# A change to a kernel

A Trainium2 kernel in raw Bass. Each change is traced through the code before it is run; then its result is given, and at the end why.

## The inputs

From the reference program:

~~~python
D_MODEL = 1024
BATCH = 1
SEQ = 256
DEPTH = 2
CHUNK = 64
N_A_LAYERS = DEPTH // 2
N_B_LAYERS = DEPTH - N_A_LAYERS
MIX_WIDTH = D_MODEL
MEM_TOKENS = 256
MEM_HEADS = 4
MEM_WIDTH = D_MODEL // 4
MEM_HEAD_DIM = MEM_WIDTH // MEM_HEADS
A_WIDTH = MIX_WIDTH - MEM_WIDTH
A_HEADS = 4
A_HEAD_DIM = A_WIDTH // A_HEADS
A_CONV = 4
B_HEAD_DIM = 64
B_HEADS = A_WIDTH // B_HEAD_DIM
B_WIDTH = B_HEADS * B_HEAD_DIM
BAND_CHUNKS = 9
BAND = BAND_CHUNKS * CHUNK
KV_PAD = BAND - CHUNK
MAX_REL = 128
REL_SIZE = MAX_REL + CHUNK
D_FF = ((8 * D_MODEL // 3 + 127) // 128) * 128
FFN_CONV = 3
A_IN = 4 * A_WIDTH + 2 * A_HEADS + MEM_WIDTH
B_IN = B_WIDTH + MEM_WIDTH
EPS = 1e-6
D_FF_2 = 2816
N_NORMS = 6
HEAD_DIM = 64
CONV_CH = 512
CONV_K = 31
SWA_HQ = 8
SWA_HKV = 2
SWA_G = SWA_HQ // SWA_HKV
WINDOW = 128
BLK = 128
FOX_H = 16
AB_IN = 2 * CONV_CH + SWA_HQ * HEAD_DIM + 2 * SWA_HKV * HEAD_DIM
AB_OUT = CONV_CH + SWA_HQ * HEAD_DIM
FOX_IN = 3 * FOX_H * HEAD_DIM + FOX_H
NEG = -1e30
def setup_inputs(seed=0):
    out = dict(first_inputs(seed))
    for name, value in second_inputs(seed + 1).items():
        if name != "x":
            out[name + "_2"] = value
    return out
def setup_inputs(seed=0):
    import zlib
    import numpy as np
    out = dict(_drawn_inputs(seed))
    spreads = {}
    factors = {'a_conv_b': 5.126, 'ffn_conv_b': 3.146, 'conv_ln_b_2': 3.628}
    for name, (base, spread) in spreads.items():
        noise = np.random.default_rng([zlib.crc32(name.encode()), seed]).standard_normal(out[name].shape)
        drawn = base * np.exp(spread * noise) if base else spread * noise
        out[name] = __import__('jax').numpy.asarray(drawn.astype(out[name].dtype))
    for name, factor in factors.items():
        out[name] = (out[name] * factor).astype(out[name].dtype)
    return out
~~~

## The kernel

This version passes the check below. Parts that the changes do not touch are left out, as marked.

~~~python
from contextlib import ExitStack
import concourse.bass as bass
from concourse import mybir
F32 = mybir.dt.float32
F32R = mybir.dt.float32r
BF16 = mybir.dt.bfloat16
ALU = mybir.AluOpType
ACT = mybir.ActivationFunctionType
AXX = mybir.AxisListType.X
P = 128
D = 1024
NCH = D // P
SEQ = 256
# ... lines 14 to 16 left out
SLOTW = NCH * COLS
# ... lines 18 to 23 left out
A_DH = A_WIDTH // A_HEADS
A_CONV = 4
ACH = A_WIDTH // P
VA = A_DH + 1
DH = 64
# ... lines 29 to 32 left out
MEM_HEADS = 4
# ... lines 34 to 81 left out
PAIRS = {"a_mem": pairs("mem0", MEM_HEADS, 6),
         "band": pairs("band", B_HEADS, 0) + pairs("mem1", MEM_HEADS, 6),
         "swa": pairs("swa", SWA_HQ, 4),
         "fox": pairs("fox", FOX_H, 0)}
PAIR0 = {"a_mem": 0, "band": 2, "swa": 10, "fox": 14}
def width(kind):
    return 512 if kind.startswith("mem") else CAUSAL
def cuts(kind):
    return [(0, 256), (256, 512)] if kind.startswith("mem") else [(0, P), (P, CAUSAL)]
def build(nc, x, mem, norm_mix_g, norm_ffn_g, a_w_in, a_gate_b, a_conv_w, a_conv_b, a_head_g, a_w_out,
# ... lines 92 to 96 left out
    with ctx:
# ... lines 98 to 104 left out
        xT = sb("xT", [P, NCH, SEQ])
        act_hi = sb("act_hi", [P, NCH, SEQ], F32R)
        act_lo = sb("act_lo", [P, NCH, SEQ], F32R)
        nrm = sb("nrm", [P, NCH, SEQ])
# ... lines 109 to 138 left out
        gw = sb("gw", [P, NCH, FOX_H])
        gw_hi = sb("gw_hi", [P, NCH, FOX_H], F32R)
        gw_lo = sb("gw_lo", [P, NCH, FOX_H], F32R)
# ... lines 142 to 149 left out
        small = sb("small", [P, 2, 12])
# ... lines 151 to 156 left out
        relb = aux[:, :].rearrange("p (h k) -> p h k", h=B_HEADS)
        PADW = CONV_K - 1 + SEQ
        apad = aux[:, 0:CCH * PADW].rearrange("p (c t) -> p c t", c=CCH)
        cv = aux[:, CCH * PADW:CCH * PADW + CCH * SEQ].rearrange("p (c t) -> p c t", c=CCH)
        csg = aux[:, CCH * (PADW + SEQ):CCH * (PADW + 2 * SEQ)].rearrange("p (c t) -> p c t", c=CCH)
        prow = aux[:, 0:PARAM_TILES * P].rearrange("p (n q) -> p n q", n=PARAM_TILES)
        pool_prod = work[:, 2048 + SEQ:2048 + 2 * SEQ]
        kswap = work[:, 2048:2048 + SEQ]
        hg = qk[:, 0:NCH, :]
        out_rows = qk[:, 8:16, :].rearrange("p (b c) t -> p b (c t)", b=NTB)
        s_sb = nrm[:, :, :].rearrange("p (g c) t -> p g (c t)", g=2)
        pt_sb = work[:, 0:2048].rearrange("p (g n) -> p g n", g=2)
        DIAG_QK = 11 * SEQ // P
        diag_qk = qk[:, 5:16, :].rearrange("p c (a q) -> p (c a) q", a=2)
        diag_aux = aux[:, CCH * (PADW + 2 * SEQ):CCH * (PADW + 2 * SEQ) + (CONV_K - DIAG_QK) * P].rearrange(
            "p (n q) -> p n q", q=P)
        def diag(j):
            return diag_qk[:, j, :] if j < DIAG_QK else diag_aux[:, j - DIAG_QK, :]
        vaug = vals[:, 0:NTB * A_HEADS * VA].rearrange("p (b h e) -> p b h e", b=NTB, h=A_HEADS)
        vtok = vals[:, :].rearrange("p (b f) -> p b f", b=NTB)
# ... lines 177 to 182 stand in the diff
        w_used = sem("w_used")
        evac_act = sem("evac_act")
        evac_dve = sem("evac_dve")
        ident_ready = sem("ident_ready")
        prow_clear = sem("prow_clear")
        params_in = sem("params_in")
        tokens_in = [sem("mem_in"), sem("x_in")]
        small_in = sem("small_in")
        gw_in = sem("gw_in")
        consts = sem("consts")
        vec_const = sem("vec_const")
        in_t = sem("in_t")
        mem_hi = sem("mem_hi")
        mem_lo = sem("mem_lo")
        par_ready = sem("par_ready")
        x_ready = sem("x_ready")
        sq_done = sem("sq_done")
        stat = sem("stat")
        sq_sum = sem("sq_sum")
        rstd_ready = sem("rstd_ready")
# ... lines 203 to 206 left out
        hg_done = sem("hg_done")
# ... lines 208 to 225 left out
        h_exp = sem("h_exp")
        h_p = sem("h_p")
        h_pt = sem("h_pt")
        h_ptc = sem("h_ptc")
        h_o = sem("h_o")
        h_ohi = sem("h_ohi")
        h_olo = sem("h_olo")
# ... lines 233 to 311 left out
        def _(sp):
            def load(base, src, i=0):
# ... lines 314 to 316 left out
                dst = raw[:, r, :].rearrange("p (c n) -> p c n", c=src.shape[1])
                sp.dma_start(dst, src).then_inc(raw_landed[r], 16)
# ... lines 319 to 333 left out
            def even(n, start=0, step=COLS):
                return [start + step * j for j in range(n)]
            sp.dma_start(qk[:, 0:8, :].rearrange("p (b c) t -> p b (c t)", b=NTB),
                         mem[0].rearrange("(b p) d -> p b d", p=P)).then_inc(tokens_in[0], 16)
# ... lines 338 to 348 left out
            sp.wait_ge(x_ready, 2 * NCH)
# ... lines 350 to 379 left out
        def _(pool):
# ... lines 381 to 400 left out
            nc.gpsimd.affine_select(out=turn8[:, :], in_=turn8[:, :], compare_op=ALU.not_equal, fill=DH ** 0.5,
# ... lines 402 to 417 left out
            for h in range(A_HEADS):
                pool.wait_ge(ml_e, h + 1)
                ev = s_sb[:, h % 2, 0:CAUSAL].rearrange("p (a k) -> p a k", a=3)[:, 0:3:2, :]
# ... lines 421 to 423 left out
            for half in (0, 2):
                v = relb[CHUNK:P, :, half * P + CHUNK:(half + 1) * P]
                ins = nc.gpsimd.memset(v, NEG)
            ins.then_inc(vec_const, 1)
            pool.wait_ge(x_ready, 4 * NCH)
            nc.gpsimd.memset(apad[:, :, 0:CONV_K - 1], 0.0).then_inc(vec_const, 1)
            def alibi(n):
                if n >= 2:
                    pool.wait_ge(h_max, PAIR0["swa"] + n - 1)
                for half in range(2):
                    slope = 2.0 ** (-8.0 * (2 * n + half + 1) / SWA_HQ)
                    nc.gpsimd.tensor_scalar(swab[:, n % 2, half * CAUSAL:(half + 1) * CAUSAL], dist[:, :],
                                            -slope * DH ** 0.5, None, ALU.mult).then_inc(swab_ready, 1)
# ... lines 437 to 441 left out
            for j in range(CONV_K):
                src = apad[:, c, j:j + SEQ]
                if j == 0:
                    nc.gpsimd.tensor_scalar(cv[:, c, :], src, cols(C_CW, c), cols(C_CB, c), ALU.mult, ALU.add).then_inc(cv_pool, 1)
                    continue
                pool.wait_ge(cv_pool, j)
                nc.gpsimd.tensor_scalar(pool_prod, src, cols(C_CW, CCH * j + c), None, ALU.mult).then_inc(cv_prod, 1)
# ... lines 449 to 453 left out
        def _(act):
            def split_hi(base, i=0):
# ... lines 456 to 461 left out
                nc.scalar.copy(w_hi[:, r, :], raw[:, r, :]).then_inc(hi_done, 1)
# ... lines 463 to 465 left out
            def apply_hi(a, col, u, free):
                if free:
                    act.wait_ge(w_used, free)
                for c in range(NCH):
                    act.wait_ge(x_ready, NCH * u + c + 1)
                    nc.scalar.activation(act_hi[:, c, :], xT[:, c, :], ACT.Copy, scale=cols(col, c)).then_inc(act_hi_done, 1)
# ... lines 472 to 474 left out
            def post_squares(j, last, f):
# ... lines 476 to 478 left out
                nc.scalar.activation(nrm[:, 2 * j:2 * j + 2, :], acc[j][:, :], ACT.Square).then_inc(sq_done, 2)
            def final_squares(u):
                for j in range(4):
                    act.wait_ge(x_ready, NCH * u + 2 * j + 2)
                    nc.scalar.activation(nrm[:, 2 * j:2 * j + 2, :], xT[:, 2 * j:2 * j + 2, :], ACT.Square).then_inc(sq_done, 2)
            def ffn(f, conv, n):
# ... lines 485 to 502 left out
                def up_hi(s):
                    act.wait_ge(ff_hid, STEPS * f + s + 1)
                    nc.scalar.copy(hid_hi[:, :, :], hid[:, :, :]).then_inc(ff_hi, 1)
# ... lines 506 to 516 left out
                    one(i)
                if alone:
                    one(STEPS - 1)
            def projection(first, n, take=None, after=None, ahead=()):
                for t in range(first, first + n):
                    if t - first not in ahead:
                        split_hi(t + 2)
                    if take:
                        take(t, t - first)
                    if after and t - first in after:
                        after[t - first]()
            def out_projection(first):
                for j in range(4):
                    split_hi(first + j + 2)
                    post_squares(j, first + 3, None)
            def exps(phase, n):
                kind, h, _ = PAIRS[phase][n]
                g = PAIR0[phase] + n
                sm = small[:, g % 2, :]
                act.wait_ge(h_max, g + 1)
# ... lines 537 to 543 stand in the diff
                                                   bias=sm[:, c:c + 1], scale=DH ** -0.5, accum_out=sm[:, 4 + c:5 + c])
                if kind == "swa":
                    ins = nc.scalar.activation(sm[:, 8:12], sm[:, 8:12], ACT.Exp)
                ins.then_inc(h_exp, 1)
            def pt_copy(phase, n):
                kind, _, _ = PAIRS[phase][n]
                g, w = PAIR0[phase] + n, width(kind)
                act.wait_ge(h_pt, g + 1)
# ... lines 552 to 562 stand in the diff
                    if 1 <= n <= last:
                        pt_copy(phase, n - 1)
                    if n < last:
                        exps(phase, n)
                    if n >= 2:
                        o_hi(phase, n - 2)
            def log_sigmoid(n, k):
                act.wait_ge(gates_z, n)
                nc.scalar.activation(lf_sb[:, :, 0:k], za_sb[:, :, 0:k], ACT.Exp, scale=-1.0).then_inc(gates_e, 1)
                act.wait_ge(gates_e, 2 * n - 1)
                nc.scalar.activation(za_sb[:, :, 0:k], lf_sb[:, :, 0:k], ACT.Ln, bias=1.0).then_inc(gates_e, 1)
            rows = [(norm_mix_g, 0, 0, 16), (norm_ffn_g, 0, 16, 16), (kv_norm_g, 0, 32, 8), (final_g, 0, 40, 8),
                    (a_conv_w, 0, 48, 48), (a_conv_b, 0, 96, 12), (a_head_g, 0, 108, 6),
                    (norm_g_2, 1, 0, 96), (conv_ln_g_2, 1, 96, 4), (conv_ln_b_2, 1, 100, 4),
                    (ffn_conv_w[0], 2, 0, 66), (ffn_conv_b[0], 2, 66, 22),
                    (ffn_conv_w[1], 3, 0, 66), (ffn_conv_b[1], 3, 66, 22),
                    (conv_w_2, 4, 0, 124), (conv_b_2, 4, 124, 4)]
            act.wait_ge(prow_clear, 1)
            for src, tile, at, n in rows:
                dims = "abc"[:len(src.shape) - 1]
                v = src.rearrange(f"{' '.join(dims)} (r q) -> ({' '.join(dims)} r) q", q=P) if dims else \
                    src.rearrange("(r q) -> r q", q=P)
                act.dma_start(prow[at:at + n, tile, :], v).then_inc(params_in, 16)
            for j in range(4):
                act.wait_ge(in_t, j + 1)
                nc.scalar.copy(act_hi[:, 2 * j:2 * j + 2, :], acc[j][:, :]).then_inc(mem_hi, 1)
# ... lines 589 to 592 left out
            nc.scalar.copy(gw_hi[:, :, 0:8], gw[:, :, 0:8]).then_inc(gw_split, 1)
# ... lines 594 to 620 left out
            for h in range(A_HEADS):
                act.wait_ge(ml_x, h + 1)
                nc.scalar.activation(s_sb[:, h % 2, 0:CAUSAL], p_sb[:, h % 2, 0:CAUSAL], ACT.Exp).then_inc(ml_e, 1)
            for h in range(A_HEADS):
# ... lines 625 to 627 left out
                for b in range(NTB):
                    ins = nc.scalar.activation(work[:, 2048 + b * SEQ:2048 + b * SEQ + A_DH], hm[:, b, h * A_DH:(h + 1) * A_DH], ACT.Square,
                                               accum_out=small[:, 0, 2 * h + b:2 * h + b + 1])
                ins.then_inc(ml_ss, 1)
            act.wait_ge(ml_ss, A_HEADS)
            nc.scalar.activation(small[:, 1, 0:8], small[:, 0, 0:8], ACT.Sqrt, bias=eps[:, :], scale=1.0 / A_DH).then_inc(ml_std, 1)
            for c in range(ACH):
                act.wait_ge(ml_y, c + 1)
                nc.scalar.copy(act_hi[:, c, :], nrm[:, c, :]).then_inc(ml_yhi, 1)
            attention("a_mem")
# ... lines 638 to 647 left out
            attention("band")
# ... lines 649 to 677 left out
            nc.scalar.activation(cv[:, PE_CHUNK, :], acc[0][:, 0:SEQ], ACT.Identity, bias=cols(C_CB, PE_CHUNK)).then_inc(cv_pe_out, 1)
            attention("swa")
# ... lines 680 to 684 left out
            for c in range(CCH):
# ... lines 686 to 689 left out
                nc.scalar.copy(act_hi[:, c, :], nrm[:, c, :]).then_inc(cv_hi, 1)
# ... lines 691 to 698 left out
            squares()
            ffn(4, False, 11)
            post(12, T_FOX - 1, 4)
            apply_hi(9, C_NG2 + 64, 9, T_FOX)
            split_hi(T_FOX + 1)
            act.wait_ge(gw_in, 32)
            nc.scalar.copy(gw_hi[:, :, :], gw[:, :, :]).then_inc(gw_split, 1)
            squares()
            projection(T_FOX, 12, None, {0: lambda: deviation(13), 2: lambda: log_sigmoid(2, FOX_H)})
            attention("fox")
            out_projection(T_FOXOUT)
            deviation(14)
            apply_hi(10, C_NG2 + 80, 10, T_FOXOUT + 4)
            squares()
            ffn(5, False, 15)
            post(16, SLOTS - 1, 5)
            for b in range(NTB):
                for q in range(2):
                    act.wait_ge(out_t, 2 * b + q + 1)
                    nc.scalar.copy(out_rows[:, b, 512 * q:512 * (q + 1)], acc[2 * b + q][:, :]).then_inc(out_sb, 1)
# ... lines 719 to 724 stand in the diff
                dve.wait_ge(dve_step, chain[0])
            def split_lo(base, i=0):
                if isinstance(i, int) and base + RING * i >= SLOTS:
                    return
                r = base % RING
                dve.wait_ge(hi_done, base + RING * i + 1)
                nc.vector.tensor_tensor(w_lo[:, r, :], raw[:, r, :], w_hi[:, r, :], ALU.subtract).then_inc(lo_done, 1)
            def deviation(n):
                dve.wait_ge(std_done, n + 1)
                nc.vector.reciprocal(rstd[:, :], rstd[:, :]).then_inc(rstd_ready, 1)
                dve.wait_ge(rstd_ready, n + 1)
            def part(a, col, c):
                dve.wait_ge(act_hi_done, NCH * a + c + 1)
                nc.vector.scalar_tensor_tensor(out=act_lo[:, c, :], in0=xT[:, c, :], scalar=cols(col, c), in1=act_hi[:, c, :],
                                               op0=ALU.mult, op1=ALU.subtract).then_inc(act_lo_done, 1)
            def parts_of(a, col):
                for c in range(NCH):
                    part(a, col, c)
            def sum_squares(n):
                dve.wait_ge(sq_done, NCH * (n + 1))
                step(nc.vector.tensor_tensor(nrm[:, 0:4, :], nrm[:, 0:4, :], nrm[:, 4:8, :], ALU.add))
                nc.vector.tensor_tensor(nrm[:, 0:2, :], nrm[:, 0:2, :], nrm[:, 2:4, :], ALU.add).then_inc(sq_sum, 1)
            def residual(j, last, f):
                bank_ready(dve, last, j, f)
                xs = xT[:, 2 * j:2 * j + 2, :].rearrange("p c t -> p (c t)")
                nc.vector.tensor_tensor(xs, acc[j][:, :], xs, ALU.add).then_inc(x_ready, 2)
            def weigh_output(n, j, col):
                dve.wait_ge(sq_done, NCH * n + 2 * j + 2)
# ... lines 753 to 759 stand in the diff
                    h2, xs = hg[:, 2 * j:2 * j + 2, :], xT[:, 2 * j:2 * j + 2, :]
                    step(nc.vector.tensor_tensor(h2, h2, rstd2, ALU.mult))
                    nc.vector.scalar_tensor_tensor(out=xs, in0=h2, scalar=factor, in1=xs, op0=ALU.mult,
                                                   op1=ALU.add).then_inc(x_ready, 2)
            def ffn_post(n, col):
                for j in range(4):
                    weigh_output(n, j, col)
                post(n, 0.5)
            def ffn(f, conv, n):
                t0 = FFN_AT[f]
                def gate(t, s, i=0):
                    split_lo(t + 2, i)
                    if isinstance(s, int) and s == 0:
                        deviation(n)
                    elif conv:
                        dve.wait_ge(ff_conv, STEPS * f + s)
                    else:
                        dve.wait_ge(ff_act, STEPS * f + s)
                    dve.wait_ge(w_used, t + RING * i + 1)
                    nc.vector.tensor_tensor(gate_acc[:, :, :], pj[t % RING][:, :].rearrange("p (j t) -> p j t", j=2), rstd2,
# ... lines 780 to 820 left out
            def projection(first, n, take=None, after=None, before=None):
                for t in range(first, first + n):
                    split_lo(t + 2)
                    if before and t - first in before:
                        before[t - first]()
                    if take:
                        dve.wait_ge(w_used, t + 1)
                        take(t, t - first)
                    if after and t - first in after:
                        after[t - first]()
            def halves(t):
                return pj[t % RING][:, :].rearrange("p (a n) -> p a n", a=2)
            def features_out(dst):
                def take(t, j):
                    nc.vector.tensor_tensor(dst(j), halves(t), rstd2, ALU.mult).then_inc(evac_dve, 1)
                return take
            def tokens_out(dst):
                def take(t, j):
                    for b in range(NTB):
                        ins = nc.vector.tensor_scalar(dst(j)[:, b, :], halves(t)[:, b, :], rtok[:, b:b + 1], None, ALU.mult)
                    ins.then_inc(evac_dve, 1)
                return take
            def token_rstd(n):
                dve.wait_ge(tok_ps, n)
                nc.vector.tensor_copy(rtok[:, :], st[:, SEQ:SEQ + NTB]).then_inc(tok_ready, 1)
                dve.wait_ge(tok_ready, n)
# ... lines 847 to 853 stand in the diff
                if kind.startswith("mem"):
                    step(nc.vector.tensor_reduce(sm[:, 0:4], ps[:, :].rearrange("p (a k) -> p a k", a=4), AXX, ALU.max))
                elif kind == "band":
                    for b, (lo, hi) in enumerate(cuts(kind)):
                        ins = nc.vector.tensor_reduce(sm[:, b:4:2], ps[:, :].rearrange("p (a k) -> p a k", a=2)[:, :, lo:hi],
                                                      AXX, ALU.max)
                    step(ins)
                else:
                    if kind == "swa":
                        dve.wait_ge(swab_ready, 2 * n + 2)
                    for half in range(2):
                        bias = swab[:, n % 2, half * CAUSAL:(half + 1) * CAUSAL] if kind == "swa" else causal[:, :]
                        for b, (lo, hi) in enumerate(cuts(kind)):
                            c = 2 * half + b
                            ins = nc.vector.tensor_tensor_reduce(ss[:, half * 512 + lo:half * 512 + hi],
                                                                 ps[:, half * 512 + lo:half * 512 + hi], bias[:, lo:hi],
                                                                 1.0, NEG, ALU.add, ALU.max, sm[:, c:c + 1])
                    step(ins)
                if kind == "swa":
                    sk = sink8[:, h:h + 2].rearrange("p (a b) -> p a b", b=1).to_broadcast([P, 2, 2])
                    sk1 = sink[:, h:h + 2].rearrange("p (a b) -> p a b", b=1).to_broadcast([P, 2, 2])
                    m4 = sm[:, 0:4].rearrange("p (a b) -> p a b", a=2)
                    step(nc.vector.tensor_tensor(m4, m4, sk, ALU.max))
                    step(nc.vector.tensor_scalar(sm[:, 0:4], sm[:, 0:4], -DH ** -0.5, None, ALU.mult))
                    nc.vector.tensor_tensor(sm[:, 8:12].rearrange("p (a b) -> p a b", a=2), m4, sk1, ALU.add).then_inc(h_max, 1)
                else:
                    nc.vector.tensor_scalar(sm[:, 0:4], sm[:, 0:4], -DH ** -0.5, None, ALU.mult).then_inc(h_max, 1)
            def probs(phase, n):
                kind, _, _ = PAIRS[phase][n]
                g = PAIR0[phase] + n
                sm = small[:, g % 2, :]
                dve.wait_ge(h_exp, g + 1)
                if kind == "swa":
                    step(nc.vector.tensor_tensor(sm[:, 4:8], sm[:, 4:8], sm[:, 8:12], ALU.add))
                step(nc.vector.reciprocal(sm[:, 4:8], sm[:, 4:8]))
                for half in range(2):
                    for b, (lo, hi) in enumerate(cuts(kind)):
                        p = p_sb[:, g % 2, half * 512 + lo:half * 512 + hi]
                        ins = nc.vector.tensor_scalar(p, p, sm[:, 4 + 2 * half + b:5 + 2 * half + b], None, ALU.mult)
                ins.then_inc(h_p, 1)
# ... lines 894 to 910 stand in the diff
                dve.wait_ge(gates_ps, n)
                width = zcol + k
                for b in range(NTB):
                    ins = nc.vector.scalar_tensor_tensor(out=z_sb[:, b, 0:width], in0=st[:, b * width:(b + 1) * width],
                                                         scalar=rtok[:, b:b + 1], in1=bias, op0=ALU.mult, op1=ALU.add)
                step(ins)
                zk = z_sb[:, :, zcol:width]
                nc.vector.scalar_tensor_tensor(out=za_sb[:, :, 0:k], in0=zk, scalar=-1.0, in1=zk, op0=ALU.mult,
                                               op1=ALU.max).then_inc(gates_z, 1)
                dve.wait_ge(gates_e, 2 * n)
                nc.vector.scalar_tensor_tensor(out=lf_sb[:, :, 0:k], in0=z_sb[:, :, zcol:width], scalar=0.0,
                                               in1=za_sb[:, :, 0:k], op0=ALU.min, op1=ALU.subtract).then_inc(gates_lf, 1)
            for j in range(4):
                dve.wait_ge(mem_hi, j + 1)
                nc.vector.tensor_tensor(act_lo[:, 2 * j:2 * j + 2, :], acc[j][:, :].rearrange("p (c t) -> p c t", c=2),
                                        act_hi[:, 2 * j:2 * j + 2, :], ALU.subtract).then_inc(mem_lo, 1)
            split_lo(0)
            split_lo(1)
            def take_mem(t, j):
                dst = mv[:, j // 2, :, :] if j % 2 else mk[:, j // 2, :, :]
                nc.vector.tensor_copy(dst, pj[t % RING][:, :].rearrange("p (a n) -> p a n", a=2)).then_inc(evac_dve, 1)
            def take_x():
                for j in range(4):
                    dve.wait_ge(in_t, 5 + j)
                    nc.vector.tensor_copy(xT[:, 2 * j:2 * j + 2, :], acc[j][:, :].rearrange("p (c t) -> p c t", c=2)).then_inc(x_ready, 2)
            def take_params():
# ... lines 937 to 939 left out
                nc.vector.tensor_copy(par[:, 512:640], acc[0][:, 0:P]).then_inc(par_ready, 1)
            projection(T_MEM, 4, take_mem, {0: take_x, 1: take_params})
            dve.wait_ge(small_in, 64)
            nc.vector.tensor_scalar(sink8[:, :], sink[:, :], DH ** 0.5, None, ALU.mult)
# ... lines 944 to 951 left out
            def take_qk(t, j):
# ... lines 953 to 960 left out
                for back in (1, 2, 3):
# ... lines 962 to 966 left out
                    if back < 3:
                        step(ins)
# ... lines 969 to 993 left out
            def a_running():
                dve.wait_ge(gates_t, 1)
                step(nc.vector.tensor_scalar(cum[:, 0, P:], st[0:A_HEADS, SEQ:2 * SEQ], 0.0, None, ALU.max))
                for k in range(8):
                    s, d, back = k % 2, (k + 1) % 2, 1 << k
                    step(nc.vector.tensor_tensor(cum[:, d, P:], cum[:, s, P:], cum[:, s, P - back:P + SEQ - back], ALU.max))
# ... lines 1000 to 1017 left out
            def weigh(h):
# ... lines 1019 to 1022 left out
                nc.vector.scalar_tensor_tensor(out=pt_sb[:, h % 2, 0:CAUSAL], in0=acc[h % 2][:, 0:CAUSAL], scalar=A_DH ** -0.5,
                                               in1=s_sb[:, h % 2, 0:CAUSAL], op0=ALU.mult, op1=ALU.mult).then_inc(ml_p, 1)
            def divide(h):
                dve.wait_ge(ml_num, h + 1)
                num = acc[2 + h % 2][:, 0:2 * VA].rearrange("p (b e) -> p b e", b=2)
                den = small[:, 1, 2 * h:2 * h + 2]
                ps = num[:, :, A_DH:VA].rearrange("p b e -> p (b e)")
                step(nc.vector.scalar_tensor_tensor(out=den, in0=ps, scalar=-1.0, in1=emm[:, :, h:h + 1].rearrange("p b e -> p (b e)"),
                                                    op0=ALU.mult, op1=ALU.max))
                step(nc.vector.tensor_tensor(den, ps, den, ALU.max))
                step(nc.vector.reciprocal(den, den))
# ... lines 1034 to 1046 left out
            step(nc.vector.reciprocal(small[:, 1, 0:8], small[:, 1, 0:8]))
            dve.wait_ge(ml_h, A_HEADS)
            for h in range(A_HEADS):
                for b in range(NTB):
                    hs = hm[:, b, h * A_DH:(h + 1) * A_DH]
                    ins = nc.vector.tensor_scalar(hs, hs, small[:, 1, 2 * h + b:2 * h + b + 1], None, ALU.mult)
            ins.then_inc(ml_hn, 1)
            for c in range(ACH + 1):
# ... lines 1055 to 1060 left out
                if c >= 1:
                    dve.wait_ge(ml_yhi, c)
                    nc.vector.tensor_tensor(act_lo[:, c - 1, :], nrm[:, c - 1, :], act_hi[:, c - 1, :],
                                            ALU.subtract).then_inc(ml_ylo, 1)
            attention("a_mem")
# ... lines 1066 to 1088 left out
            attention("band")
# ... lines 1090 to 1097 left out
            for c in range(NCH):
                nc.vector.scalar_tensor_tensor(out=xT[:, c, :], in0=xT[:, c, :], scalar=cols(C_FINAL, c), in1=rstd[:, :],
                                               op0=ALU.mult, op1=ALU.mult).then_inc(x_ready, 1)
# ... lines 1101 to 1108 left out
            def take_u(t, j):
                if j == 0:
                    dve.wait_ge(evac_act, 5)
                    step(nc.vector.tensor_tensor(csg[:, 0:2, :], csg[:, 0:2, :], rstd2, ALU.mult))
                    step(nc.vector.tensor_tensor(csg[:, 2:4, :], csg[:, 2:4, :], rstd2, ALU.mult))
# ... lines 1114 to 1128 left out
            def tap(c, j):
                src = apad[:, c, j:j + SEQ]
                if j == 0:
                    nc.vector.tensor_scalar(cv[:, c, :], src, cols(C_CW, c), cols(C_CB, c), ALU.mult, ALU.add).then_inc(cv_y, 1)
                else:
                    dve.wait_ge(cv_y, DVE_CHUNKS * (j - 1) + c + 1)
                    nc.vector.scalar_tensor_tensor(out=cv[:, c, :], in0=src, scalar=cols(C_CW, 4 * j + c), in1=cv[:, c, :],
# ... lines 1136 to 1142 left out
            attention("swa", some_taps)
# ... lines 1144 to 1151 left out
            step(nc.vector.reciprocal(rstd[:, :], rstd[:, :]))
# ... lines 1153 to 1156 left out
            for c in range(CCH):
                dve.wait_ge(cv_hi, c + 1)
                nc.vector.tensor_tensor(act_lo[:, c, :], nrm[:, c, :], act_hi[:, c, :], ALU.subtract).then_inc(cv_lo, 1)
# ... lines 1160 to 1179 left out
            def f_sums():
                dve.wait_ge(gates_c, 2)
                nc.vector.tensor_scalar(c_sb[:, :, :], st[:, 64:64 + NTB * FOX_H].rearrange("p (b h) -> p b h", b=2), DH ** 0.5,
# ... lines 1183 to 1190 left out
            attention("fox")
# ... lines 1192 to 1197 left out
        def _(pe):
            def three(dst, w, a, start, stop):
                nc.tensor.matmul(dst, w[0], a[0], start=start, stop=False, skip_group_check=True)
                nc.tensor.matmul(dst, w[0], a[1], start=False, stop=False, skip_group_check=True)
                return nc.tensor.matmul(dst, w[1], a[0], start=False, stop=stop, skip_group_check=True)
# ... lines 1203 to 1205 left out
            def acts(k, lo=0, n=SEQ):
                return act_hi[:, k, lo:lo + n], act_lo[:, k, lo:lo + n]
            def slot_ready(base, i=0):
                pe.wait_ge(lo_done, base + RING * i + 1)
            def feature_major(base, bank, i=0, widths=2):
                slot_ready(base, i)
                for m in range(widths):
                    for k in range(NCH):
                        ins = three(bank[:, m * SEQ:(m + 1) * SEQ], weights(base, k * COLS + m * P), acts(k),
                                    start=k == 0, stop=k == NCH - 1)
                return ins
            def token_major(base, bank, i=0, lo=0, n=COLS, at=0, ready=True):
                if ready:
                    slot_ready(base, i)
                for b in range(NTB):
                    for k in range(NCH):
                        ins = three(bank[:, at + b * n:at + (b + 1) * n], acts(k, b * P, P), weights(base, k * COLS + lo, n),
                                    start=k == 0, stop=k == NCH - 1)
                return ins
            def down(base, i=0, done=None):
                slot_ready(base, i)
                for c in range(NCH):
                    for k in range(2):
                        ins = three(acc[c // 2][:, c % 2 * SEQ:(c % 2 + 1) * SEQ], weights(base, k * D + c * P),
                                    (hid_hi[:, k, :], hid_lo[:, k, :]), start=False, stop=False)
                    if done and c % 2 and c < NCH - 1:
# ... lines 1232 to 1234 left out
            def square_mean(n, j):
                pe.wait_ge(sq_done, NCH * n + 2 * j + 2)
                for c in (2 * j, 2 * j + 1):
                    ins = nc.tensor.matmul(st[:, 0:SEQ], mean_w[:, :], nrm[:, c, :], start=c == 0, stop=c == NCH - 1)
# ... lines 1239 to 1241 left out
                pe.wait_ge(sq_sum, LIGHT.index(n) + 1)
                nc.tensor.matmul(st[:, 0:SEQ], mean_w[:, :], nrm[:, 0, :], start=True, stop=False)
                nc.tensor.matmul(st[:, 0:SEQ], mean_w[:, :], nrm[:, 1, :], start=False, stop=True).then_inc(stat, 1)
            def token_rstd(n):
                pe.wait_ge(rstd_ready, n + 1)
                for b in range(NTB):
                    ins = nc.tensor.matmul(st[:, SEQ + b:SEQ + b + 1], rstd[:, b * P:(b + 1) * P], ident[:, 0:1], start=True,
                                           stop=True, skip_group_check=True)
                ins.then_inc(tok_ps, 1)
            def first_slot(base, dst, a):
                slot_ready(base)
                for k in range(NCH):
                    pe.wait_ge(act_hi_done, NCH * a + k + 1)
                    for m in range(2):
                        w, d = weights(base, k * COLS + m * P), dst[:, m * SEQ:(m + 1) * SEQ]
                        nc.tensor.matmul(d, w[0], act_hi[:, k, :], start=k == 0 and m == 0, stop=False, skip_group_check=True)
                        nc.tensor.matmul(d, w[1], act_hi[:, k, :], start=False, stop=False, skip_group_check=True)
                for k in range(NCH):
                    pe.wait_ge(act_lo_done, NCH * a + k + 1)
                    for m in range(2):
# ... lines 1262 to 1270 stand in the diff
                light_mean(n)
                feature_major(t0 + 1, pj[(t0 + 1) % RING]).then_inc(w_used, 1)
                with pe.Fori(1, STEPS) as i:
                    pe.wait_ge(ff_raw, STEPS * f + i)
                    feature_major(t0 - 1, pj[(t0 - 1) % RING], i).then_inc(w_used, 1)
                    pe.wait_ge(ff_up, STEPS * f + i)
                    feature_major(t0, pj[t0 % RING], i).then_inc(w_used, 1)
                    pe.wait_ge(ff_lo, STEPS * f + i)
                    down(t0 + 1, i)
                pe.wait_ge(ff_lo, STEPS * (f + 1))
                def done(j):
                    if heavy and j:
                        square_mean(heavy, j - 1)
                down(t0 + RING * STEPS - 1, 0, done)
                if heavy:
                    square_mean(heavy, 2)
                    square_mean(heavy, 3)
            def project(first, n, form, a=None, after=None):
                for t in range(first, first + n):
# ... lines 1290 to 1297 left out
            def project_out(first, heavy=None):
                for j in range(4):
                    feature_major(first + j, acc[j]).then_inc(w_used, 1)
                    if heavy and j:
                        square_mean(heavy, j - 1)
                if heavy:
                    square_mean(heavy, 3)
            def head_qk(kind, h):
                rows = slice(DH * (h % 2), DH * (h % 2) + DH)
                if kind == "band":
                    return qk[rows, h // 2, :], qk[rows, 6 + h // 2, :]
                if kind == "fox":
                    return qk[rows, h // 2, :], qk[rows, 8 + h // 2, :]
                if kind == "swa":
                    keys = qk[rows, 4, :] if h // 4 == h % 2 else kswap[rows, :]
                    return qk[rows, h // 2, :], keys
                return qm[rows, h // 2, :], mk[rows, int(kind[3]), h // 2, :]
            def head_v(kind, h, b):
                if kind.startswith("mem"):
                    return mv[:, int(kind[3]), b, h * DH:(h + 1) * DH]
                if kind == "swa":
                    h = h // 4
                return vtok[:, b, h * DH:(h + 1) * DH]
# ... lines 1321 to 1332 stand in the diff
                        if kind == "fox":
                            ins = nc.tensor.matmul(dst[:, lo:hi], ident[0:FOX_H, h:h + 1].to_broadcast([FOX_H, P]),
                                                   rowc[:, 0:hi - lo], start=False, stop=True, skip_group_check=True)
                        if kind == "band":
                            ins = nc.tensor.matmul(dst[:, lo:hi], turn8[:, :], relb[:, h, lo:hi], start=False, stop=True,
                                                   skip_group_check=True)
                ins.then_inc(h_s, 1)
            def turns(phase, n):
# ... lines 1341 to 1363 stand in the diff
                    first = 0 if kind.startswith("mem") else P
# ... lines 1365 to 1371 stand in the diff
                        scores(phase, n)
                    if 1 <= n <= last:
# ... lines 1374 to 1379 stand in the diff
                for b in range(NTB):
                    for k in range(NCH):
                        ins = three(st[:, b * width:(b + 1) * width], acts(k, b * P, P),
                                    (gw_hi[:, k, 0:width], gw_lo[:, k, 0:width]), start=k == 0, stop=k == NCH - 1)
                ins.then_inc(gates_ps, 1)
            def cumulate(n, k):
                pe.wait_ge(gates_lf, n)
                nc.tensor.matmul(st[:, 64:64 + k], tri[:, 0:P], lf_sb[:, 0, 0:k], start=True, stop=True)
                nc.tensor.matmul(st[:, 64 + k:64 + 2 * k], tri[:, P:2 * P], lf_sb[:, 0, 0:k], start=True, stop=False)
                nc.tensor.matmul(st[:, 64 + k:64 + 2 * k], tri[:, 0:P], lf_sb[:, 1, 0:k], start=False, stop=True).then_inc(gates_c, 1)
            pe.wait_ge(ident_ready, 2)
            tok = [qk[:, 0:8, :].rearrange("p (b c) t -> p b (c t)", b=NTB), qk[:, 8:16, :].rearrange("p (b c) t -> p b (c t)", b=NTB)]
            def turn_tokens(n):
                pe.wait_ge(tokens_in[n], 16)
                for j in range(4):
                    if n:
                        pe.wait_ge(mem_lo, j + 1)
                    for c in range(2):
                        for b in range(NTB):
                            ins = nc.tensor.transpose(acc[j][:, c * SEQ + b * P:c * SEQ + (b + 1) * P],
                                                      tok[n][:, b, (2 * j + c) * P:(2 * j + c + 1) * P], ident[:, :])
                    ins.then_inc(in_t, 1)
            def turn_params():
                pe.wait_ge(params_in, 16 * 16)
                pe.wait_ge(x_ready, 2)
                for n in range(PARAM_TILES):
                    ins = nc.tensor.transpose((st if n < 4 else acc[0])[:, n % 4 * P:(n % 4 + 1) * P], prow[:, n, :], ident[:, :])
# ... lines 1407 to 1437 left out
            def keys_queries(h):
# ... lines 1439 to 1441 left out
                for lo, n, s0, t0 in ((0, SEQ, 0, 0), (SEQ, P, P, P)):
                    for i, (c, r0, rows) in enumerate(pieces):
                        rs = slice(r0, r0 + rows)
                        ins = nc.tensor.matmul(acc[h % 2][:, lo:lo + n], qk[rs, ACH + c, s0:s0 + P], qk[rs, c, t0:t0 + n],
                                               start=i == 0, stop=i == len(pieces) - 1, skip_group_check=True)
                ins.then_inc(ml_s, 1)
            def numerator(h):
# ... lines 1449 to 1451 left out
                bank = acc[2 + h % 2]
# ... lines 1453 to 1471 left out
            attention("a_mem")
# ... lines 1473 to 1480 left out
            attention("band")
# ... lines 1482 to 1493 left out
            for j in range(CONV_K):
                ins = nc.tensor.matmul(acc[0][:, 0:SEQ], diag(j), apad[:, PE_CHUNK, j:j + SEQ], start=j == 0,
# ... lines 1496 to 1499 left out
            attention("swa")
# ... lines 1501 to 1525 left out
            attention("fox")
            project_out(T_FOXOUT, heavy=14)
            ffn(5, 10, 10, 15, heavy=16)
            for b in range(NTB):
                for q in range(2):
                    pe.wait_ge(x_ready, NCH * 12)
                    for c in range(4):
                        ins = nc.tensor.transpose(acc[2 * b + q][:, c * P:(c + 1) * P], xT[:, 4 * q + c, b * P:(b + 1) * P], ident[:, :])
                    ins.then_inc(out_t, 1)
INPUTS = ["x", "mem", "norm_mix_g", "norm_ffn_g", "a_w_in", "a_gate_b", "a_conv_w", "a_conv_b", "a_head_g", "a_w_out",
# ... lines 1536 to 1552 left out
~~~

## The check

Each version is built for the chip and then run in the instruction-level simulator with its race detector on. The run must end, and the outputs must be finite and agree with the reference within bounds. A version can fail by a data race, a semaphore race, a deadlock, NaN or inf, wrong values, a read of memory that it has not written, or a refusal by the build. The simulator fills memory that was never written with NaN and refuses most reads of bytes that still belong to an earlier tile.

## Change 1, to the kernel above

~~~diff
--- before.py
+++ after.py
@@ -177,6 +177,12 @@
         two = [ctx.enter_context(nc.psum_tensor(f"two{j}", [P, 1024], F32)) for j in range(4)]
         bank = [two[j // 2][:, j % 2 * 512:(j % 2 + 1) * 512] for j in range(8)]
         acc, pj, st = bank[0:4], bank[4:7], bank[7]
+        place, before = {}, {}
+        for phase, ways in (("a_mem", (0, 1)), ("band", (0, 1, 2, 3)), ("swa", (1, 2, 3)), ("fox", (0, 1, 2, 3))):
+            for n in range(len(PAIRS[phase])):
+                g = PAIR0[phase] + n
+                place[g] = two[ways[n % len(ways)]]
+                before[g] = PAIR0[phase] + n - len(ways) + 1 if n >= len(ways) else 0
         raw_landed = [sem(f"raw_landed{r}") for r in range(RING)]
         hi_done = sem("hi_done")
         lo_done = sem("lo_done")
@@ -537,7 +543,7 @@
                 if g >= 2:
                     act.wait_ge(h_pt, g - 1)
                 for half in range(2):
-                    src = two[2 + g % 2][:, half * 512:] if kind[:3] in ("mem", "ban") else s_sb[:, g % 2, half * 512:]
+                    src = place[g][:, half * 512:] if kind[:3] in ("mem", "ban") else s_sb[:, g % 2, half * 512:]
                     for b, (lo, hi) in enumerate(cuts(kind)):
                         c = 2 * half + b
                         ins = nc.scalar.activation(p_sb[:, g % 2, half * 512 + lo:half * 512 + hi], src[:, lo:hi], ACT.Exp,
@@ -552,11 +558,11 @@
                 if g >= 2:
                     act.wait_ge(h_o, g - 1)
                 nc.scalar.copy(pt_sb[:, g % 2, :].rearrange("p (a n) -> p a n", a=2)[:, :, 0:w],
-                               two[0][:, :].rearrange("p (a n) -> p a n", a=2)[:, :, 0:w]).then_inc(h_ptc, 1)
+                               place[g][:, :].rearrange("p (a n) -> p a n", a=2)[:, :, 0:w]).then_inc(h_ptc, 1)
             def o_hi(phase, n):
                 g, c = PAIR0[phase] + n, PAIRS[phase][n][2]
                 act.wait_ge(h_o, g + 1)
-                nc.scalar.copy(act_hi[:, c, :], acc[2 + g % 2][:, 0:SEQ]).then_inc(h_ohi, 1)
+                nc.scalar.copy(act_hi[:, c, :], place[g][:, 0:SEQ]).then_inc(h_ohi, 1)
             def attention(phase):
                 last = len(PAIRS[phase])
                 for n in range(last + 2):
@@ -719,6 +725,7 @@
         @block.vector
         def _(dve):
             chain = [0]
+            hg_count = [0]
             def step(ins):
                 chain[0] += 1
                 ins.then_inc(dve_step, 1)
@@ -753,7 +760,9 @@
                 for c in (2 * j, 2 * j + 1):
                     ins = nc.vector.tensor_scalar(hg[:, c, :], acc[j][:, c % 2 * SEQ:(c % 2 + 1) * SEQ], cols(col, c), None, ALU.mult)
                 if j == 3:
-                    step(ins)
+                    hg_count[0] += 1
+                    ins.then_inc(hg_done, 1)
+                    dve.wait_ge(hg_done, hg_count[0])
             def post(n, factor):
                 deviation(n)
                 for j in range(4):
@@ -847,7 +856,7 @@
             def scores(phase, n):
                 kind, h, _ = PAIRS[phase][n]
                 g = PAIR0[phase] + n
-                sm, ps, ss = small[:, g % 2, :], two[2 + g % 2], s_sb[:, g % 2, :]
+                sm, ps, ss = small[:, g % 2, :], place[g], s_sb[:, g % 2, :]
                 dve.wait_ge(h_s, g + 1)
                 if g >= 2:
                     dve.wait_ge(h_exp, g - 1)
@@ -894,17 +903,17 @@
             def o_lo(phase, n):
                 g, c = PAIR0[phase] + n, PAIRS[phase][n][2]
                 dve.wait_ge(h_ohi, g + 1)
-                nc.vector.tensor_tensor(act_lo[:, c, :], acc[2 + g % 2][:, 0:SEQ], act_hi[:, c, :],
+                nc.vector.tensor_tensor(act_lo[:, c, :], place[g][:, 0:SEQ], act_hi[:, c, :],
                                         ALU.subtract).then_inc(h_olo, 1)
             def attention(phase, between=None):
                 last = len(PAIRS[phase])
                 for n in range(last + 3):
                     if 1 <= n <= last:
                         probs(phase, n - 1)
+                    if n >= 3:
+                        o_lo(phase, n - 3)
                     if n < last:
                         scores(phase, n)
-                    if n >= 3:
-                        o_lo(phase, n - 3)
                     if between:
                         between(n)
             def log_sigmoid(n, k, bias, zcol):
@@ -1262,9 +1271,13 @@
                         ins = nc.tensor.matmul(dst[:, m * SEQ:(m + 1) * SEQ], w_hi[:, base % RING, k * COLS + m * P:k * COLS + (m + 1) * P],
                                                act_lo[:, k, :], start=False, stop=k == NCH - 1, skip_group_check=True)
                 return ins
+            HG_BEFORE = {3: 2, 4: 3, 5: 5}
             def ffn(f, a, u, n, heavy=None):
                 t0 = FFN_AT[f]
-                pe.wait_ge(x_ready, NCH * (u + 1))
+                if f in HG_BEFORE:
+                    pe.wait_ge(hg_done, HG_BEFORE[f])
+                else:
+                    pe.wait_ge(x_ready, NCH * (u + 1))
                 for j in range(4):
                     nc.tensor.matmul(acc[j][:, :], zero[:, 0:P], zero[:, :], start=True, stop=True)
                 first_slot(t0, pj[t0 % RING], a).then_inc(w_used, 1)
@@ -1321,12 +1334,12 @@
             def scores(phase, n):
                 kind, h0, _ = PAIRS[phase][n]
                 g = PAIR0[phase] + n
-                if n >= 2:
-                    pe.wait_ge(h_exp, g - 1)
+                if before[g]:
+                    pe.wait_ge(h_olo, before[g])
                 for half in range(2):
                     h = h0 + half
                     q, k = head_qk(kind, h)
-                    dst = two[2 + g % 2][:, half * 512:(half + 1) * 512]
+                    dst = place[g][:, half * 512:(half + 1) * 512]
                     for b, (lo, hi) in enumerate(cuts(kind)):
                         ins = nc.tensor.matmul(dst[:, lo:hi], q[:, b * P:(b + 1) * P], k[:, 0:hi - lo], start=True,
                                                stop=kind not in ("fox", "band"), skip_group_check=True)
@@ -1341,23 +1354,19 @@
                 kind, _, _ = PAIRS[phase][n]
                 g = PAIR0[phase] + n
                 pe.wait_ge(h_p, g + 1)
-                if n >= 1:
-                    pe.wait_ge(h_ptc, g)
                 blocks = [(0, 0), (256, 128), (128, 256), (384, 384)] if kind.startswith("mem") else \
                     [(0, 0), (128, 128), (256, 256)]
                 for half in range(2):
                     for src, dst in blocks:
-                        ins = nc.tensor.transpose(acc[half][:, dst:dst + P],
+                        ins = nc.tensor.transpose(place[g][:, half * 512 + dst:half * 512 + dst + P],
                                                   p_sb[:, g % 2, half * 512 + src:half * 512 + src + P], ident[:, :])
                 ins.then_inc(h_pt, 1)
             def values(phase, n):
                 kind, h0, _ = PAIRS[phase][n]
                 g = PAIR0[phase] + n
                 pe.wait_ge(h_ptc, g + 1)
-                if n >= 2:
-                    pe.wait_ge(h_olo, g - 1)
                 for half in range(2):
-                    dst = acc[2 + g % 2][DH * half:DH * (half + 1), :]
+                    dst = place[g][DH * half:DH * (half + 1), :]
                     pt = pt_sb[:, g % 2, half * 512:(half + 1) * 512]
                     nc.tensor.matmul(dst[:, 0:SEQ], head_v(kind, h0 + half, 0), pt[:, 0:SEQ], start=True, stop=False,
                                      skip_group_check=True)
@@ -1365,7 +1374,7 @@
                     ins = nc.tensor.matmul(dst[:, first:SEQ], head_v(kind, h0 + half, 1), pt[:, SEQ:2 * SEQ - first],
                                            start=False, stop=True, skip_group_check=True)
                 ins.then_inc(h_o, 1)
-            def attention(phase):
+            def attention(phase, between=None):
                 last = len(PAIRS[phase])
                 for n in range(last + 2):
                     if n < last:
@@ -1374,6 +1383,8 @@
                         turns(phase, n - 1)
                     if n >= 2:
                         values(phase, n - 2)
+                    if between:
+                        between(n)
                 pe.wait_ge(h_olo, PAIR0[phase] + last)
             def narrow(width, n):
                 pe.wait_ge(tok_ready, n)
~~~

### Trace

1. The diff in order.
- PSUM map: `place[g]` gives pair g one two-bank tensor, and `before[g]` gives a count for `h_olo`.
- ACT `exps`, `pt_copy` and `o_hi` read `place[g]` instead of `two[2 + g % 2]`, `two[0]` and `acc[2 + g % 2]`.
- DVE `weigh_output` at j == 3 increments and waits on `hg_done` instead of `dve_step`.
- DVE `scores` and `o_lo` read `place[g]`, and `o_lo` now comes ahead of `scores` in a trip.
- PE `ffn` waits on `hg_done` for f = 3, 4, 5 instead of `x_ready`.
- PE `scores`, `turns` and `values` write `place[g]`. The waits on `h_exp` (scores), `h_ptc` (turns) and `h_olo` (values) go, and scores gains a wait on `h_olo`.
- PE `attention` gains an optional `between`, which no printed call passes.

2. The table by hand. `A_WIDTH` is 768, so `B_HEADS` is 12.
- a_mem: g = 0, 1 in two[0], two[1], before 0.
- band: six band pairs and two mem pairs, g = 2..9. g = 2..5 take two[0..3]; g = 6 returns to two[0] with before = 2+4-4+1 = 3.
- swa: g = 10, 11, 12 in two[1], two[2], two[3]; g = 13 in two[1] with before = 10+3-3+1 = 11.
- fox: g = 14..21; g = 18 in two[0] with before 15, g = 21 in two[3] with before 18.

`h_olo` reaches k+1 when pair k is split. Count 3 frees g = 2, 11 frees g = 10, and 18 frees g = 17. Each matches the earlier tenant of the same slot.

3. Is one tensor safe through a pair's stages? Scores fill both banks, then `h_s`. DVE reads, then `h_max`; ACT exps read for mem and band, then `h_exp`. `probs` waits on `h_exp` g+1, and `turns` waits on `h_p` g+1, so both readers are finished before a transpose overwrites the scores. For swa and fox the score read is DVE's own reduction, before `h_max`. `pt_copy` waits on `h_pt` g+1. `values` waits on `h_ptc` g+1 before writing columns 0:256 of the first bank. `o_hi` waits on `h_o`, `o_lo` on `h_ohi`. Every change of engine on these banks has a semaphore.

4. Do the removed waits guard anything else? The `h_exp` wait guarded only the score bank. `p_sb[g % 2]` keeps ACT's `h_pt` g-1, `pt_sb[g % 2]` keeps `h_o` g-1, and `small` and `s_sb` keep DVE's `h_exp` g-1. The `h_ptc` wait in turns guarded the shared acc[0], acc[1], and the `h_olo` wait in values the shared acc[2], acc[3]; neither area is shared between live pairs now. Different places are disjoint banks, so the bank × quadrant collision the Trainium skill describes in its PSUM page needs one place, which step 3 orders.

5. Transposes and flags. `half * 512 + dst` with dst up to 384 and width 128 ends at 512 or 1024, so none crosses a bank. Values use start=True at partitions 0-63 and 64-127, separate quadrants. The second matmul adds on columns `first:SEQ` of the group just opened. Stale score bits are cleared by the start.

6. Can the new wait close a cycle? The tightest case is swa, n = 3: PE waits for `o_lo` of g = 10. PE trip 2 has already issued scores(2), turns(1) and values(0). ACT trip 2 does pt_copy(1), exps(2), o_hi(0). DVE trip 3 does probs(2), which needs exps(2), then o_lo(0), then scores(3). With `o_lo` ahead of `scores`, DVE does not need `h_s` 14 before raising `h_olo` to 11, so PE proceeds. In the four-way phases, PE trip 4 waits for the pair of trip 0, split in DVE trip 3. The drain trips at last+1 and last+2 still run o_lo for the last two pairs. No cycle.

7. Do phase starts write banks still being read? The first scores have before 0. Banks 4-7 were already written by the old first two scores of each phase. Banks 0-3 are new as unguarded score targets. For band the preceding FFN's acc readers raise `x_ready`, and for fox `post` raises it after them; `apply_hi` needs it before the projections. For swa, bank 0 holds the PE-made convolution that ACT reads as `acc[0][:, 0:SEQ]`; ways 1, 2, 3 leave that bank alone until after the phase's final `h_olo` wait.

8. For a_mem, scores(0) and scores(1) write acc[0..3]. `weigh` and `divide` read these banks earlier, and DVE raises `ml_hn` after them. The PE lines between the numerators and attention, which turn hm and show their banks and waits, are left out. An unguarded last evacuation from acc[0] or acc[1] would be a race. No printed line shows one, so this stays an open risk.

9. `hg_done` count. The printed norm columns give six norms per layer and two layers. Calls reaching j == 3 are: after ffn 2 (1), mix output (2), ffn 3 (3), ffn 4 (4), fox output (5), ffn 5 (6). `HG_BEFORE = {3: 2, 4: 3, 5: 5}` matches the output immediately ahead of each FFN. The DVE wait on its own count replaces the former step, so hg is finished before the following in-place multiply. Any other use of the already declared semaphore would be in left-out lines.

10. Does the earlier release of acc hurt? The zero matmuls write acc[0..3]. `weigh_output` waits on `sq_done` NCH*n+2j+2 before it reads acc[j], so ACT's square of that bank precedes `hg_done` too. DVE is strict FIFO by the Trainium skill's TensorE page, and j = 3 is the last reader. `post` then works on hg and xT in SBUF. `first_slot` still waits on `act_hi_done` per chunk, which follows `x_ready`, so no activation is read early.

11. Names and legality: the loop runs after `two` exists and before the engine blocks. The DVE projection's `before` parameter shadows the table only locally. Operands are the same kinds of PSUM views as before.

12. Weighing: reuse counts, in-place stages, trip order and `hg_done` counts all close. The riskiest new access is the first score of a_mem into acc, whose predecessor is not printed; the riskiest visible reuse is g = 13 over g = 10, closed by `pe.wait_ge(h_olo, before[g])`. The forecast is a pass, with a possible data race at a_mem as the alternative.

Verdict before the run: it passes the check (chance of passing: 76 in 100).

### Result

The version passed the check.

## Why change 1 passed

A near version deadlocked:

~~~text
DeadlockException: Deadlock detected!
simulate(): machine quiescent with 40 timeline(s) still parked — deadlock:
  core 0 I-1455: parked on SemWait { wait: SyncWait { sync_type: semaphore, id: 151, ant_name: Some("h_pt"), wait_mode: sem_ge_imm, wait_value: Some(13), wait_reg: None }, receive_overhead_ns: 4 }
  core 0 I-284: parked on SemWait { wait: SyncWait { sync_type: semaphore, id: 104, ant_name: Some("lo_done"), wait_mode: sem_ge_imm, wait_value: Some(144), wait_reg: None }, receive_overhead_ns: 0 }
[cut]
~~~

From that version to this one:

~~~diff
--- before.py
+++ after.py
@@ -911,8 +911,8 @@
                     if 1 <= n <= last:
                         probs(phase, n - 1)
+                    if n >= 3:
+                        o_lo(phase, n - 3)
                     if n < last:
                         scores(phase, n)
-                    if n >= 3:
-                        o_lo(phase, n - 3)
                     if between:
                         between(n)
~~~

The tightest reuse is in swa, where `ways` is `(1, 2, 3)`: g = 13 takes `two[1]` back from g = 10. PE runs `pe.wait_ge(h_olo, before[g])` with `before[13]` = 11, so DVE must split g = 10 first. In DVE trip 3 this version runs `o_lo(phase, n - 3)` for g = 10 ahead of `scores(phase, n)`, and nothing that `o_lo` needs depends on g = 13: `h_ohi` 11 follows `values(0)`, issued in PE trip 2.

The near version had the two calls the other way round. DVE then waited in `scores` for `h_s` 14, which PE raises only after its `h_olo` wait of 11, and DVE would raise that only after `scores`. PE therefore never reached `turns` for g = 12, which raises `h_pt` to 13. The message shows a wait on `h_pt` 13; likely ACT's `pt_copy` for g = 12, `act.wait_ge(h_pt, g + 1)`. The cut message does not print the PE and DVE pair, so that cycle comes from the code.

Band and fox have four places: PE trip 4 needs the split made in DVE trip 3, so either order works there. The deciding rule is the code's: each engine's stream meets its waits in program order.

On a chip. No chip run of this version is shown, and a pass in the simulator leaves that open.

The trace in hindsight. The forecast was right. Step 6 decided it: it took swa n = 3, found that PE needs `h_olo` 11, and placed `o_lo` of g = 10 before the DVE wait for `h_s` 14. The near run confirms that the order of those two calls is what prevents the cycle. Step 8 left the a_mem entry open on left-out PE lines, and step 9 inferred the order of the `hg_done` calls partly from left-out code. The passing run settles both for the simulator: no race was reported at a_mem, and no `hg_done` wait failed.

To carry over. When a ring of buffers gets a wait on its final consumer, run the first reuse of the shortest ring by hand, and check that the consumer's engine reaches that release before any wait on the work being held back.
